# A change to a kernel

A Trainium2 kernel in Tile. Each change is traced through the code before it is run; then its result is given, and at the end why.

## The inputs

From the reference program:

~~~python
D_MODEL = 1024
BATCH = 1
SEQ = 512
DEPTH = 2
N_MIXERS = 2
EXPAND = 2
D_INNER = EXPAND * D_MODEL
M_HEADS = 4
M_HEAD_DIM = D_INNER // M_HEADS
CONV_WIDTH = 4
G_HEADS = 4
G_KEY_DIM = D_INNER // 2
G_KEY_HEAD = G_KEY_DIM // G_HEADS
G_VAL_HEAD = D_INNER // G_HEADS
G_GATE_RANK = 16
G_GATE_TAU = 16.0
G_IN_WIDTH = 2 * G_KEY_DIM + 2 * D_INNER + G_GATE_RANK
CHUNK = 64
NORM_EPS = 1e-6
N_MLSTM_LAYERS = (DEPTH + 1) // 2
N_GLA_LAYERS = DEPTH // 2
kernel_name = 'hybrid_mlstm_gla_sandwich'
_drawn_inputs = setup_inputs
def setup_inputs(seed: int = 0) -> dict:
    key = jax.random.key(seed)
    ks = jax.random.split(key, 24)
    nA, nB, E, D = N_MLSTM_LAYERS, N_GLA_LAYERS, D_INNER, D_MODEL
    def nrm(k, shape, scale=1.0):
        return jax.random.normal(k, shape, jnp.float32) * scale
    f_bias = jnp.linspace(3.0, 6.0, M_HEADS, dtype=jnp.float32)[None, :] + nrm(ks[10], (nA, M_HEADS), 0.1)
    i_bias = nrm(ks[11], (nA, M_HEADS), 0.1)
    return {
        'x': nrm(ks[0], (BATCH, SEQ, D)),
        'pre_norm_w': 1.0 + nrm(ks[1], (DEPTH, D), 0.02),
        'post_norm_w': 1.0 + nrm(ks[2], (DEPTH, D), 0.02),
        'm_w_in': nrm(ks[3], (nA, D, 2 * E), D ** -0.5),
        'm_conv_w': nrm(ks[4], (nA, CONV_WIDTH, E), CONV_WIDTH ** -0.5),
        'm_conv_b': nrm(ks[5], (nA, E), 0.02),
        'm_wq': nrm(ks[6], (nA, M_HEADS, M_HEAD_DIM, M_HEAD_DIM), M_HEAD_DIM ** -0.5),
        'm_wk': nrm(ks[7], (nA, M_HEADS, M_HEAD_DIM, M_HEAD_DIM), M_HEAD_DIM ** -0.5),
        'm_wv': nrm(ks[8], (nA, M_HEADS, M_HEAD_DIM, M_HEAD_DIM), M_HEAD_DIM ** -0.5),
        'm_w_gate': nrm(ks[9], (nA, 3 * E, 2 * M_HEADS), 0.1 * (3 * E) ** -0.5),
        'm_b_gate': jnp.concatenate([i_bias, f_bias], axis=-1),
        'm_norm_w': 1.0 + nrm(ks[12], (nA, E), 0.02),
        'm_skip': 1.0 + nrm(ks[13], (nA, E), 0.02),
        'm_w_out': nrm(ks[14], (nA, E, D), E ** -0.5),
        'g_w_in': nrm(ks[15], (nB, D, G_IN_WIDTH), D ** -0.5),
        'g_w_gate_up': nrm(ks[16], (nB, G_GATE_RANK, G_KEY_DIM), G_GATE_RANK ** -0.5),
        'g_b_gate': nrm(ks[17], (nB, G_KEY_DIM), 0.1),
        'g_norm_w': 1.0 + nrm(ks[18], (nB, E), 0.02),
        'g_w_out': nrm(ks[19], (nB, E, D), E ** -0.5),
    }
def setup_inputs(seed=0):
    import zlib
    import numpy as np
    out = dict(_drawn_inputs(seed))
    spreads = {}
    factors = {}
    for name, (base, spread) in spreads.items():
        noise = np.random.default_rng([zlib.crc32(name.encode()), seed]).standard_normal(out[name].shape)
        drawn = base * np.exp(spread * noise) if base else spread * noise
        out[name] = __import__('jax').numpy.asarray(drawn.astype(out[name].dtype))
    for name, factor in factors.items():
        out[name] = (out[name] * factor).astype(out[name].dtype)
    return out
~~~

## The kernel

This version passes the check below. Parts that the changes do not touch are left out, as marked.

~~~python
from contextlib import ExitStack
import numpy as np
import concourse.bass as bass
import concourse.tile as tile
from concourse import mybir
from concourse._compat import with_exitstack
F32 = mybir.dt.float32
F32R = mybir.dt.float32r
I32 = mybir.dt.int32
AF = mybir.ActivationFunctionType
ALU = mybir.AluOpType
AX = mybir.AxisListType
P = 128
T = 512
D = 1024
E = 2048
KD = D // P
KE = E // P
NH = 4
HT = 4
EPS = 1e-6
NEG = -1.0e30
OFF = [0, 512, 896, 1152]
WID = [512, 384, 256, 128]
SW = 1280
PV_PRE = 0
PV_POST = 16
PV_CW = 32
PV_CB = 96
PV_MNW = 112
PV_SKIP = 128
PV_GB = 144
PV_GNW = 152
PV_BI = 168
PV_BF = 169
NPV = 170
MAX_HALF = 32.0
NT2 = 59
LA = 3
FLA = 2
HLA = 6
NRAW = 3
def exact_scores(nc, A, G, qraw, kraw, sq, masks, tmps, pss, mm, lvl_masks):
    for i in range(2):
        nc.sync.dma_start(masks[i], lvl_masks[i])
    e, sc = tmps
    for h in range(NH):
        nc.vector.memset(A[h], 0.0)
        for lv, half in enumerate([256, 128, 64, 32, 16, 8, 4, 2, 1, 0]):
            for i in range(2):
                g, q, k = (z[2 * h + i] for z in (G, qraw, kraw))
                if half == 0:
                    nc.vector.tensor_copy(sq[i], q)
                    nc.vector.tensor_copy(sq[2 + i], k)
                    continue
                gb = g.rearrange("p (b t) -> p b t", t=2 * half)
                nc.vector.tensor_sub(e.rearrange("p (b t) -> p b t", t=2 * half), gb,
                                     gb[:, :, half - 1:half].broadcast_to(list(gb.shape)))
                nc.scalar.activation(e, e, AF.Abs)
                nc.scalar.activation(e, e, AF.Exp, scale=-1.0 / 16)
                nc.vector.tensor_mul(sq[i], q, e)
                nc.vector.tensor_mul(sq[2 + i], k, e)
            if half >= P:
                for sb in range(4):
                    s0 = sb * P
                    if s0 % (2 * half) >= half:
                        continue
                    t0 = s0 - s0 % (2 * half) + half
                    ps = pss[sb % 2]
                    for i in range(2):
                        mm(ps[:, 0:half], sq[2 + i][:, s0:s0 + P], sq[i][:, t0:t0 + half], i == 0, i == 1)
                    a0 = OFF[sb] + t0 - s0
                    nc.scalar.mul(A[h][:, a0:a0 + half], ps[:, 0:half], 1.0 / 16)
                continue
            m = masks[(lv - 2) // 4][:, (lv - 2) % 4 * P:((lv - 2) % 4 + 1) * P]
            for sb in range(4):
                ps = pss[sb % 2]
                sl = slice(sb * P, (sb + 1) * P)
                for i in range(2):
                    mm(ps[:, 0:P], sq[2 + i][:, sl], sq[i][:, sl], i == 0, i == 1)
                nc.scalar.mul(sc[:, sl], ps[:, 0:P], 1.0 / 16)
                nc.vector.copy_predicated(A[h][:, OFF[sb]:OFF[sb] + P], m, sc[:, sl])
@with_exitstack
def tile_mlstm_gla(ctx, tc, xT, pvec, cst, wg, wgv, w_min, w_qk, w_v, w_mout,
                   w_gqk, w_gr, w_gu, w_gv, w_gz, w_gout, pw, lvl_masks, out):
    nc = tc.nc
    cp = ctx.enter_context(tc.tile_pool(name="cp", bufs=1))
    wp = ctx.enter_context(tc.tile_pool(name="wp", bufs=3))
    tp = ctx.enter_context(tc.tile_pool(name="tp", bufs=1))
    dp = ctx.enter_context(tc.tile_pool(name="dp", bufs=1, space=bass.MemoryType.DRAM))
    pp = ctx.enter_context(tc.tile_pool(name="pp", bufs=1, space=bass.MemoryType.PSUM))
    ctx.enter_context(tc.manual_schedule(engines={mybir.EngineType.PE, mybir.EngineType.Activation,
                                                  mybir.EngineType.DVE}))
    def t2(name, dt=F32):
        return tp.tile([P, T], dt, tag="t2", bufs=NT2, name=name)
    def t2s(name, n, dt=F32):
        return [t2(f"{name}{i}", dt) for i in range(n)]
    def t5(name, dt=F32):
        return tp.tile([P, SW], dt, tag="t5", bufs=7, name=name)
    def psum(name):
        return pp.tile([P, T], F32, tag="ps", bufs=8, name=name)
    def mm(out, lhsT, rhs, start, stop, more=False):
        nc.tensor.matmul(out, lhsT=lhsT, rhs=rhs, start=start, stop=stop, skip_group_check=more)
    HALF = [slice(0, T // 2), slice(T // 2, T)]
    FULL = slice(0, T)
    table = [None]
    def use(name):
        if table[0] != name:
            nc.scalar.preload_act_table_set(name)
            table[0] = name
    LNEXP, SILU = "natural_log_exp_and_others", "silu_and_others"
    def split(hi, lo, src):
        nc.scalar.copy(hi, src)
        nc.vector.tensor_sub(lo, src, hi.bitcast(F32))
    jobs, laters, steps, spare = [], [], [], []
    def job(fn, *srcs, n=1, b=0, la=LA):
        jobs.append((fn, srcs, n, b, la))
    def later(k, fn):
        laters.append([k, fn])
    def load_raw(src):
        raw = wp.tile([P, 1024], F32, tag="raw", name="raw")
        nc.sync.dma_start(raw, src)
        return raw
    def split_chunk(raw, kind):
        if kind == "ring":
            hi = wp.tile([P, 1024], F32R, tag="whi", bufs=4, name="whi")
            lo = wp.tile([P, 1024], F32R, tag="wlo", bufs=4, name="wlo")
        elif kind == "keep":
            hi, lo = t5("khi", F32R)[:, 0:1024], t5("klo", F32R)[:, 0:1024]
        else:
            hi, lo = t2s("khi", 2, F32R), t2s("klo", 2, F32R)
            for i in range(2):
                split(hi[i], lo[i], raw[:, i * T:(i + 1) * T])
            return hi, lo
        split(hi, lo, raw)
        return [hi[:, 0:T], hi[:, T:]], [lo[:, 0:T], lo[:, T:]]
    def part(w, off, n):
        return w[off // T][:, off % T:off % T + n]
    def run_jobs():
        srcs = [x for j in jobs for x in j[1]]
        loads = [(i, x) for i, s in enumerate(srcs) for x in s["loads"]]
        got = [[] for _ in srcs]
        formed, ready = [], []
        n = dict(load=0, live=0)
        def load_some():
            while n["load"] < len(loads):
                i, (ap, home) = loads[n["load"]]
                if home is None and n["live"] == NRAW or home and i > len(ready) + HLA:
                    break
                if home is None:
                    got[i].append(load_raw(ap))
                    n["live"] += 1
                else:
                    got[i].append(home())
                    nc.sync.dma_start(got[i][-1], ap)
                n["load"] += 1
        def form_some():
            while len(formed) < min(len(ready) + 1 + FLA, len(srcs)):
                load_some()
                i = len(formed)
                s = srcs[i]
                if len(got[i]) < len(s["loads"]):
                    break
                formed.append(s["form"](*got[i]) if s["form"] else got[i][0])
                n["live"] -= s["free"][0]
        used = 0
        for fn, ss, steps_n, b, la in jobs:
            used += len(ss)
            while len(ready) < min(used + la, len(srcs)):
                form_some()
                i = len(ready)
                ready.append(split_chunk(formed[i], srcs[i]["kind"]))
                if srcs[i]["after"]:
                    srcs[i]["after"]()
                n["live"] -= srcs[i]["free"][1]
            due = [x for x in laters if x[0] <= 1]
            for x in laters:
                x[0] -= 1
            for x in due:
                laters.remove(x)
                x[1]()
            for _ in range(steps_n):
                if steps:
                    steps.pop(0)()
            for _ in range(b):
                if spare:
                    spare.pop(0)()
            fn(*ready[used - len(ss):used])
        assert not steps and not laters and not spare
        jobs.clear()
    def source(loads, kind="ring", form=None, after=None, free=(0, 1)):
        return dict(loads=loads, kind=kind, form=form, after=after, free=free)
    ring = lambda ap: source([(ap, None)])
    use(SILU)
    xt = t2s("x", KD)
    pv = cp.tile([P, NPV], F32, name="pv")
    nc.scalar.dma_start(pv, pvec)
    def col(i, rows=P):
        return pv[0:rows, i:i + 1]
    raw0 = [wp.tile([P, 1024], F32, tag="raw", name="raw") for _ in range(2)]
    cs = cp.tile([P, 4 * P + 20], F32, name="cs")
    def load_half(i, j):
        sl = slice(j * T, (j + 1) * T)
        nc.sync.dma_start(raw0[i][:, sl], w_min[i][:, sl])
    for k in range(KD):
        nc.sync.dma_start(xt[k], xT[k * P:(k + 1) * P])
        if k < 2:
            load_half(k, 0)
        elif k == 3:
            load_half(0, 1)
            load_half(1, 1)
    nc.sync.dma_start(cs, cst)
    ident = cs[:, 0:P]
    ones_f = cs[:, P:2 * P]
    selg = cs[:, 3 * P:4 * P]
    csr = cp.tile([P, 3 * P + 20], F32R, name="csr")
    ident_r = csr[:, 0:P]
    ones_r = csr[:, P:2 * P]
    mneg_r = csr[:, 2 * P:3 * P]
    sel_r = csr[:, 3 * P:3 * P + 20]
    epst = cp.tile([P, 1], F32, name="epst")
    nc.vector.memset(epst, EPS)
    tiny = cp.tile([P, 1], F32, name="tiny")
    nc.vector.memset(tiny, 1e-37)
    warm = t2("warm", F32R)
    nc.vector.memset(warm.bitcast(F32), 0.0)
    wps = psum("warm")
    for _ in range(9):
        mm(wps, warm[:, 0:P], warm, True, True)
    def rstd_of(accs, n, sl=FULL):
        ps = psum("ssq")[:, sl]
        for i, acc in enumerate(accs):
            mm(ps, ones_f, acc[:, sl], i == 0, i == len(accs) - 1)
        rs = t2("rs")
        use(LNEXP)
        nc.scalar.activation(rs[:, sl], ps, AF.Ln, bias=epst, scale=1.0 / n)
        nc.scalar.activation(rs[:, sl], rs[:, sl], AF.Exp, scale=-0.5)
        return rs
    def add_square(acc, src, sl=FULL, eng=nc.vector):
        sq = t2("sq")
        nc.scalar.square(sq[:, sl], src)
        if acc is None:
            return sq
        eng.tensor_add(acc[:, sl], acc[:, sl], sq[:, sl])
        return acc
    def proj(ps, chunk, rhi, rlo, start=True, stop=True, sl=FULL):
        whi, wlo = chunk
        n = len(rhi)
        for k in range(n):
            wh, wl = part(whi, k * P, P), part(wlo, k * P, P)
            mm(ps, wh, rhi[k][:, sl], start and k == 0, False)
            mm(ps, wh, rlo[k][:, sl], False, False)
            mm(ps, wl, rhi[k][:, sl], False, stop and k == n - 1)
    def natural(pss, chunk, base, lhi, llo, total):
        whi, wlo = chunk
        for kk in range(2):
            k = base + kk
            wh, wl = whi[kk], wlo[kk]
            for st in range(4):
                tb = slice(st * P, (st + 1) * P)
                mm(pss[st], lhi[k][:, tb], wh, k == 0, False)
                mm(pss[st], lhi[k][:, tb], wl, False, False)
                mm(pss[st], llo[k][:, tb], wh, False, k == total - 1)
# ... lines 264 to 266 left out
    def first_mm(i, k):
        (whi, wlo), ps = first[i], fps[i]
        wh, wl = part(whi, k * P, P), part(wlo, k * P, P)
        mm(ps, wh, ghi[k], k == 0, False)
        mm(ps, wh, glo[k], False, False)
        mm(ps, wl, ghi[k], False, k == KD - 1)
    def split_half(raw, hl, i):
        sl = slice(i * T, (i + 1) * T)
        split(hl[0][:, sl], hl[1][:, sl], raw[:, sl])
    wfirst = [[wp.tile([P, 1024], F32R, tag=t, bufs=4, name=t) for t in ("whi", "wlo")] for _ in range(2)]
# ... lines 277 to 296 left out
    uc_d = dp.tile([KE, P, T], F32, name="uc_d")
    gacc = psum("gacc")
    gcount = [0]
    def gate_add(w, hi, lo):
        for r in (hi, lo):
            mm(gacc[0:16, :], w, r, gcount[0] == 0, False)
            gcount[0] += 1
    vg = cp.tile([P, NH, 4, 8], F32, name="vg")
    vmean = cp.tile([P, 4 * NH], F32, name="vmean")
    def v_gate_load(h, g):
        if g < 2 and h == 0:
            st["wv5", g] = t5("wv")
        st["wv", h, g] = st["wv5", g // 2 % 2][:, g % 2 * T:(g % 2 + 1) * T]
        nc.sync.dma_start(st["wv", h, g], wgv[h, g:g + 1, :].broadcast_to([P, T]))
    def v_gate(h, g, i):
        j, w, o = t2("vp"), st["wv", h, g], vg[:, h, i, g:g + 1]
        if (g + i) % 2 and (h < NH - 1 or g < 4):
            nc.gpsimd.tensor_mul(j, V[h][i], w)
            later(2, lambda: nc.scalar.activation(j, j, AF.Copy, accum_out=o))
        else:
            nc.vector.scalar_tensor_tensor(j, V[h][i], 1.0, w, op0=ALU.mult, op1=ALU.mult, accum_out=o)
        if i == 3 and g + 4 < 8:
            v_gate_load(h, g + 4)
    def v_gates(h):
        for g in (0, 1, 2, 3):
            v_gate_load(h, g)
        spare.extend([lambda g=g, i=i: v_gate(h, g, i) for g in range(8) for i in range(4)])
    def v_gates_end():
        for h in range(1, NH):
            nc.vector.tensor_add(vg[:, 0], vg[:, 0], vg[:, h])
        for i in range(4):
            mm(gacc[0:8, i * P:(i + 1) * P], vg[:, 0, i, :], ident, False, i == 3)
    A = [None] * NH
    V = [None] * NH
    st = {}
    uh, ul, ch, cl, q, kq = ({} for _ in range(6))
    def u_split(n, src):
        uh[n], ul[n] = t2("uhi", F32R), t2("ulo", F32R)
        split(uh[n], ul[n], src)
# ... lines 336 to 341 left out
        def act():
            uc = t2("uc")
            use(SILU)
            nc.scalar.activation(uc, c, AF.Silu)
            ch[n], cl[n] = t2("chi", F32R), t2("clo", F32R)
            split(ch[n], cl[n], uc)
            us = t2("us")
            nc.scalar.mul(us, uc, col(PV_SKIP + n))
            nc.sync.dma_start(uc_d[n], us)
        later(1, act)
    def u_scaled(ns, pss):
        us = t2s("u32", len(ns))
        for u, ps in zip(us, pss):
            nc.vector.tensor_mul(u, ps, st["rsx"])
        for n, u in zip(ns, us):
            u_split(n, u)
        steps.extend([lambda n=n, u=u: u_conv(n, u) for n, u in zip(ns, us)])
    def h_step(ks):
        hs = t2s("hf", len(ks))
        for k, hf in zip(ks, hs):
            nc.vector.scalar_tensor_tensor(hf, xt[k], col(PV_PRE + k), st["rsx"], op0=ALU.mult, op1=ALU.mult)
        for k, hf in zip(ks, hs):
            split(hhi[k], hlo[k], hf)
# ... lines 365 to 386 left out
    def v_evac(h, pss):
        V[h] = t2s(f"V{h}", 4)
        for i in range(4):
            nc.scalar.activation(V[h][i], pss[i], AF.Copy, accum_out=vmean[:, 4 * h + i:4 * h + i + 1])
        c = vmean[:, 4 * h:4 * h + 4]
        nc.vector.tensor_scalar_mul(c, c, -1.0 / T)
        v_gates(h)
    def v_job(h, c):
        def run(chunk):
            if c == 0:
                st["v"] = [psum("v") for _ in range(4)]
            pss = st["v"]
            natural(pss, chunk, 2 * c, [uh[4 * h + i] for i in range(4)], [ul[4 * h + i] for i in range(4)], 4)
            if c == 1:
                later(1, lambda: v_evac(h, pss))
        job(run, ring(w_v[2 * h + c]), n=1, b=4)
# ... lines 403 to 416 left out
            def gates():
                for e in range(2):
                    n = 4 * h + 2 * c + e
                    gate_add(wgr[:, 16 * which + n, :], *d[n])
            later(2 if h else 3, gates)
        job(run, ring(w_qk[which, 2 * h + c]), n=1, b=(1, 4, 4, 6)[h])
    def score(h):
        A[h] = t5(f"A{h}")
        for sb in range(4):
            ps = psum("sc")
# ... lines 427 to 441 left out
        def run(chunk):
            ps = psum("z")
            proj(ps, chunk, *((ghi, glo) if early else (hhi, hlo)))
            def evac():
                zs[i] = t2(f"z{i}")
                if early:
                    nc.vector.tensor_mul(zs[i], ps, st["rsx"])
                else:
                    nc.scalar.copy(zs[i], ps)
                raw_z.append(i)
            later(1, evac)
        job(run, ring(w_min[16 + i]), n=n, b=b)
    def silu_z():
        use(SILU)
        for i in raw_z:
            nc.scalar.activation(zs[i], zs[i], AF.Silu)
        raw_z.clear()
# ... lines 459 to 473 left out
    br = tp.tile([P, T], F32R, tag="br", name="br")
    ac = cp.tile([P, 4 * R16], F32, name="ac")
    g = {}
    def rows(name):
        g[name] = t2(name)[0:R16, :]
        return g[name]
    def gates1():
        v_gates_end()
        nc.vector.memset(br.bitcast(F32), 0.0)
        nc.vector.memset(rows("zr"), 0.0)
        nc.scalar.copy(rows("gs"), gacc[0:16, :])
# ... lines 485 to 505 left out
    def gates3():
        nc.scalar.copy(br[0:16, :], g["bb"])
        nc.scalar.copy(br[64:80, :], g["mrow"])
        nc.vector.tensor_sub(br[32:48, :], g["bb"], br[0:16, :].bitcast(F32))
        nc.vector.tensor_sub(br[96:112, :], g["mrow"], br[64:80, :].bitcast(F32))
        aps = psum("aps")
        for sb in range(4):
            nc.tensor.transpose(aps[:, sb * R16:(sb + 1) * R16], g["ar"][:, sb * P:(sb + 1) * P],
                                ident[0:R16, 0:R16])
        nc.vector.tensor_copy(ac, aps[:, 0:4 * R16])
    yhi, ylo = [None] * KE, [None] * KE
    S, VS, EM = {}, {}, {}
    def split_scores(h):
        S[h] = t5("shi", F32R), t5("slo", F32R)
        split(*S[h], A[h])
    W = {}
    def decay(h):
        use(LNEXP)
        W[h] = t5("w")
        for sb in range(4):
            ps = psum("dm")
# ... lines 527 to 536 left out
    def weigh(h):
        nc.vector.tensor_mul(A[h], A[h], W[h])
    def split_v(h):
        VS[h] = t2s("vhi", 4, F32R), t2s("vlo", 4, F32R)
        for i in range(4):
            hi, lo = VS[h][0][i], VS[h][1][i]
            vm = vmean[:, 4 * h + i:4 * h + i + 1]
            nc.scalar.activation(hi, V[h][i], AF.Identity, bias=vm)
            nc.vector.scalar_tensor_tensor(lo, V[h][i], vm, hi.bitcast(F32), op0=ALU.add, op1=ALU.subtract)
    def attend(ps, h, vt):
        vs = slice(vt * P, (vt + 1) * P)
        (shi, slo), (vhi, vlo) = S[h], VS[h]
        for sb in range(4):
            o = ps[:, sb * P:T]
            sl = slice(OFF[sb], OFF[sb] + WID[sb])
            mm(o, vhi[sb][:, vs], shi[:, sl], sb == 0, False)
            mm(o, vhi[sb][:, vs], slo[:, sl], False, False)
            mm(o, vlo[sb][:, vs], shi[:, sl], False, sb == 3)
# ... lines 555 to 578 left out
    def m_scale(h):
        HC[h] = t2s("hc", 4)
        for vt in range(4):
            n = 4 * h + vt
            nc.vector.scalar_tensor_tensor(HC[h][vt], NUM[h][vt], col(PV_MNW + n), zs[n], op0=ALU.mult, op1=ALU.mult)
    def load_uc(n):
        st["uc", n] = t2("ucr")
        nc.sync.dma_start(st["uc", n], uc_d[n])
    def m_skip(h):
        for vt in range(4):
            n = 4 * h + vt
            if vt < 2:
                load_uc(n + 2)
            nc.gpsimd.tensor_mul(zs[n], st["uc", n], zs[n])
    def m_rstd(h):
        ps = psum("ssq")
        mm(ps, ones_f, ACC[h], True, True)
        rs = t2("rs")
        use(LNEXP)
        nc.vector.scalar_tensor_tensor(rs, ps, 1.0 / T, E2[h], op0=ALU.mult, op1=ALU.add)
        nc.scalar.activation(rs, rs, AF.Ln, bias=tiny)
        nc.scalar.activation(rs, rs, AF.Exp, scale=-0.5)
        st["rs", h] = rs
    def g_rstd(h):
        st["rs", h] = rstd_of([ACC[h]], T)
    def m_y(h, vts):
        for vt in vts:
            nc.vector.tensor_mul(HC[h][vt], HC[h][vt], st["rs", h])
        for vt in vts:
            nc.vector.tensor_add(HC[h][vt], HC[h][vt], zs[4 * h + vt])
    def y_split(h, vts):
        for vt in vts:
            n = 4 * h + vt
            yhi[n], ylo[n] = t2(f"yhi{n}", F32R), t2(f"ylo{n}", F32R)
            split(yhi[n], ylo[n], HC[h][vt])
# ... lines 614 to 642 left out
    OUT = {}
    NF = 3
    KP = KD // 2
    def pair(t):
        return t.rearrange("p (a t) -> p a t", a=2)
    def out_full(n, mid=None):
        def run(chunk):
            for half in range(2):
                OUT["ps", n, half] = psum("op")[:, HALF[half]]
                proj(OUT["ps", n, half], chunk, yhi[0:8], ylo[0:8], True, False, HALF[half])
                if mid and half == 0:
                    mid()
        job(run, ring(w_mout[2 * n]))
    def out_job(n, c, half, after=None):
        sl = HALF[half]
        def run(chunk):
# ... lines 659 to 664 left out
            if c == 1:
# ... lines 666 to 668 left out
                nc.scalar.mul(pair(OUT["o", half, n // 2])[:, n % 2, :], ps, col(PV_POST + n))
            if after:
                after()
        job(run, ring(w_mout[2 * n + c]))
    def residual(half):
        sl = HALF[half]
        xr = {}
        def load(k):
            if k < KP:
                xr[k] = t2("xr")
                nc.sync.dma_start(pair(xr[k]), x_rows(k, half))
        def rstd():
            rs = rstd_of([OUT["acc", half]], D, sl)
            OUT["rs", half] = rs[:, sl].unsqueeze(1).broadcast_to([P, 2, T // 2])
            load(0)
            load(1)
        def add(k):
            o = lambda i: OUT["o", half, i]
            if k < KP:
                nc.vector.tensor_mul(pair(o(k)), pair(o(k)), OUT["rs", half])
            if k > 1:
                x1_done(k - 2, pair(o(k - 2)), half)
            if 1 <= k <= KP:
                nc.vector.tensor_add(o(k - 1), o(k - 1), xr[k - 1])
                load(k + 1)
        return rstd, add
    def out_stage(early, after_half, done=0, ahead=0):
        for n in range(done, NF):
            out_full(n, early if n == done else None)
        for n in range(NF, NF + ahead):
            out_job(n, 0, 0)
        for half in range(2):
            for n in range(KD):
                if n >= NF + ahead * (half == 0):
                    out_job(n, 0, half)
                out_job(n, 1, half, after_half if (n, half) == (0, 1) else None)
# ... lines 705 to 714 left out
    x1_d = dp.tile([4, P, D], F32, name="x1_d")
    ghi2, glo2 = [None] * KD, [None] * KD
    def x_rows(k, half):
        return xT[2 * k * P:2 * (k + 1) * P, HALF[half]].rearrange("(a p) t -> p a t", p=P)
    acc2 = {}
    def x1_done(kp, x1, half):
# ... lines 721 to 733 left out
        def turn():
            ps, xn = psum("xt"), t2("xn")
            for j in range(2):
                for i in range(2):
                    nc.tensor.transpose(ps[:, (2 * j + i) * P:(2 * j + i + 1) * P],
                                        x1[:, i, j * P:(j + 1) * P], ident)
            nc.scalar.copy(xn, ps)
            nc.sync.dma_start(x1_d[2 * half:2 * half + 2, :, kp * 256:(kp + 1) * 256].rearrange("j p c -> p j c"),
                              xn.rearrange("p (j c) -> p j c", j=2))
        later(2, turn)
    def after_half0():
        rstd, add = residual(0)
        steps.append(rstd)
        for k in range(KP + 2):
            steps.extend([lambda k=k: add(k), lambda: None])
# ... lines 749 to 752 left out
    def gla_weights(i, part):
        if i + part == 0:
            wgrr = st["wgrr"] = t2("wgrr")[:, 0:128].rearrange("p (a b) -> p a b", b=16)
            nc.sync.dma_start(wgrr, w_gr)
            st["wg5"] = t5("wrst", F32R), t5("guw", F32R)
        wr, gw = st["wg5"]
        if part:
# ... lines 760 to 762 left out
            nc.vector.tensor_sub(guw[i][64:96], gur[64:96], guw[i][64:96].bitcast(F32))
            return
        wrst[i] = wr[:, 384 * i:384 * (i + 1)].rearrange("p (k a b c) -> p k a b c", k=4, a=3, b=2)
        gur = st["gur"] = t2("gur")
# ... lines 767 to 772 left out
    rst = tp.tile([96, T], F32R, tag="br", name="rst")
    rs1 = cp.tile([P, T], F32, name="rs1")
    rcol = cp.tile([P, 4], F32, name="rcol")
    def low_rank(half):
        sl = HALF[half]
        ps = psum("rps")[0:96, sl]
        for k in range(KD):
            lw = wrst[k // 4][:, k % 4].rearrange("p a b c -> p (a b c)")
            mm(ps, lw, ghi2[k][:, sl], k == 0, False)
            mm(ps, lw, glo2[k][:, sl], False, k == KD - 1)
        st["rps", half] = ps
    def low_rank_evac(half):
        sl = HALF[half]
        r = t2("r")[0:96, sl]
        nc.vector.tensor_mul(r, st["rps", half], rs1[0:96, sl])
        nc.scalar.copy(rst[:, sl], r)
        nc.vector.tensor_sub(rst[32:64, sl], r[32:64], rst[32:64, sl].bitcast(F32))
    def pre_rstd(half):
        sl = HALF[half]
        ps = psum("ssq")[:, sl]
        for i in range(2):
            mm(ps, ones_f, pair(acc2[half])[:, i, :], i == 0, i == 1)
        use(LNEXP)
        nc.scalar.activation(rs1[:, sl], ps, AF.Ln, bias=epst, scale=1.0 / D)
        nc.scalar.activation(rs1[:, sl], rs1[:, sl], AF.Exp, scale=-0.5)
    def rstd_columns():
        ps = psum("rc")
        for i in range(4):
            nc.tensor.transpose(ps[:, i * P:(i + 1) * P], rs1[:, i * P:(i + 1) * P], ident)
        nc.vector.tensor_copy(rcol, ps.rearrange("p (a b) -> p a b", b=P)[:, :, 0])
    G = [None] * 8
    nref = cp.tile([P, 8], F32, name="nref")
    psc, nsc, pbi, nbi = (cp.tile([P, 8], F32, name=f"gx{i}") for i in range(4))
# ... lines 806 to 827 left out
    def gqk(which, j, chunk, sl=FULL):
        raw = (qraw, kraw)[which]
        if raw[j] is None:
            raw[j] = t2("qkraw")
        ps = psum("gqk")[:, sl]
        proj(ps, chunk, ghi2, glo2, True, True, sl)
        return lambda: nc.vector.tensor_mul(raw[j][:, sl], ps, rs1[:, sl])
    def gscale(which, j):
        e = t2("e")
        use(LNEXP)
        if which == 0:
            nc.scalar.activation(e, G[j], AF.Exp, scale=psc[:, j:j + 1], bias=pbi[:, j:j + 1])
        else:
            nc.scalar.activation(e, G[j], AF.Exp, scale=nsc[:, j:j + 1], bias=nbi[:, j:j + 1])
        if j < 4 and sqk[j // 2] is None:
            sqk[j // 2] = t2s(f"sqk{j // 2}", 4)
        nc.vector.tensor_mul(sqk[j // 2 % 2][2 * which + j % 2], (qraw, kraw)[which][j], e)
    def gscore(h):
        sq = sqk[h % 2]
        A[h] = t5(f"GA{h}")
        for sb in range(4):
            ps = psum("gsc")
            o = ps[:, 0:WID[sb]]
            for i in range(2):
                mm(o, sq[2 + i][:, sb * P:(sb + 1) * P], sq[i][:, sb * P:T], i == 0, i == 1)
            nc.scalar.mul(A[h][:, OFF[sb]:OFF[sb] + WID[sb]], o, 1.0 / 16)
            d = A[h][:, OFF[sb]:OFF[sb] + P]
            nc.gpsimd.affine_select(d, d, pattern=[[1, P]], compare_op=ALU.is_ge, fill=0.0, base=0,
                                    channel_multiplier=-1)
    kept = {}
    def kept_a(w, j, kind, la=LA):
        def run(chunk):
            kept[w, j] = chunk
            later(1, gqk(w, j, chunk, HALF[0]))
        job(run, source([(w_gqk[w, j], None)], kind), n=2, la=la)
    def kept_b(w, j):
        job(lambda: later(2, gqk(w, j, kept[w, j], HALF[1])))
    head = [(0, 0), (1, 0), (0, 1), (1, 1), (0, 2)]
    job(lambda: pre_rstd(0), n=0)
    kept_a(*head[0], "keep")
    job(lambda: (rstdB(), steps.extend([lambda k=k: addB(k) for k in range(KP + 2)])), n=0)
    kept_a(*head[1], "keep")
    kept_a(*head[2], "keep2")
    job(lambda: low_rank(0), n=2)
    kept_a(*head[3], "keep2", 1)
    kept_a(*head[4], "keep2", 0)
    job(lambda: low_rank_evac(0), n=8, la=0)
    job(lambda: low_rank(1), la=0)
    kept_b(*head[0])
    job(lambda: pre_rstd(1))
    job(lambda: low_rank_evac(1))
    kept_b(*head[1])
    kept_b(*head[2])
    job(lambda: gate_up(0))
    kept_b(*head[3])
    job(lambda: gate_up(1))
    kept_b(*head[4])
    job(rstd_columns)
    def full_qk(w, j, after):
        def run(chunk):
            ev = gqk(w, j, chunk)
            later(1, lambda: (ev(), after and after()))
        job(run, ring(w_gqk[w, j]))
    rest = [(w, j) for h in range(NH) for w, j in ((0, 2 * h), (1, 2 * h), (0, 2 * h + 1), (1, 2 * h + 1))
            if (w, j) not in head]
    todo = [lambda: gate_up(2), lambda: (gscale(0, 0), gscale(1, 0)), lambda: gate_up(3),
            lambda: (gscale(0, 1), gscale(1, 1))]
    for j in range(2, 8):
        if j + 2 < 8:
            todo.append(lambda j=j: gate_up(j + 2))
        if j % 2 == 0:
            todo.append(lambda j=j: gscore(j // 2 - 1))
        if j < 7:
            todo.append(lambda j=j: (gscale(0, j), gscale(1, j)))
    for i, (w, j) in enumerate(rest):
        a, b = len(todo) * i // len(rest), len(todo) * (i + 1) // len(rest)
        full_qk(w, j, lambda fs=todo[a:b]: [f() for f in fs])
    def gv_job(h, c):
        def run(chunk):
            if c == 0:
                st["gv", h] = [psum("gv") for _ in range(4)]
            pss = st["gv", h]
            natural(pss, chunk, 2 * c, ghi2, glo2, 8)
            if c == 3:
                def evac():
                    VS[h] = t2s("gvhi", 4, F32R), t2s("gvlo", 4, F32R)
                    for i in range(4):
                        hi, lo = VS[h][0][i], VS[h][1][i]
                        nc.scalar.activation(hi, pss[i], AF.Identity, scale=rcol[:, i:i + 1])
                        nc.vector.scalar_tensor_tensor(lo, pss[i], rcol[:, i:i + 1], hi.bitcast(F32),
                                                       op0=ALU.mult, op1=ALU.subtract)
                later(1, evac)
        job(run, ring(w_gv[h, c]))
    mx = cp.tile([P, 1], F32, name="mx")
    mx1 = cp.tile([1, 1], F32, name="mx1")
    wide = cp.tile([1, 1], I32, name="wide")
    def range_test():
        mxp = psum("mxp")
        nc.tensor.transpose(mxp[0:1, 0:P], mx, ident)
        nc.vector.reduce_max(mx1, mxp[0:1, 0:P], axis=AX.X)
        nc.vector.tensor_scalar(wide, mx1, scalar1=MAX_HALF, scalar2=None, op0=ALU.is_gt)
    def branch():
        pss = [psum("lv") for _ in range(2)]
        for ps in pss:
            nc.vector.memset(ps[:, 0:1], 0.0)
        flag = nc.values_load(wide[0:1, 0:1], min_val=0, max_val=1)
        with tc.If(flag):
            exact_scores(nc, A, G, qraw, kraw, sqk[0], [t.bitcast(I32) for t in sqk[1][0:2]], sqk[1][2:4],
                         pss, mm, lvl_masks)
        table[0] = None
    def g_att(h):
        pt = t2s("pt", 4)
        acc = None
        for vt in range(4):
            n = 4 * h + vt
            ps = psum("o")
            attend(ps, h, vt)
            nc.vector.scalar_tensor_tensor(pt[vt], ps, col(PV_GNW + n), zs[n], op0=ALU.mult, op1=ALU.mult)
            acc = add_square(acc, ps)
        HC[h], ACC[h] = pt, acc
    def g_y(h, vt):
        n = 4 * h + vt
        y = HC[h][vt]
        nc.vector.tensor_mul(y, y, st["rs", h])
        if h < 2:
            Y[0, n] = y
            nc.gpsimd.tensor_sub(y[:, HALF[1]], y[:, HALF[1]], y[:, HALF[0]])
        else:
            Y[1, n - 8] = y
    def gz_job(n):
        def run(chunk):
            ps = psum("gz")
            proj(ps, chunk, ghi2, glo2)
            zs[n] = t2(f"gz{n}")
            nc.vector.tensor_mul(zs[n], ps, rs1)
            def act():
                use(SILU)
                nc.scalar.activation(zs[n], zs[n], AF.Silu)
            later(1, act)
        job(run, ring(w_gz[n]))
    job(lambda: nc.vector.reduce_max(mx, nref, axis=AX.X), n=0)
    gz_job(0)
    job(lambda: (range_test(), gscale(0, 7), gscale(1, 7)))
    gz_job(1)
    job(lambda: gscore(NH - 1))
    gz_job(2)
    job(branch)
    gz_job(3)
    for c in range(4):
        gv_job(0, c)
    job(lambda: split_scores(0))
    for h in range(NH):
        if h + 1 < NH:
            for c in range(4):
                gv_job(h + 1, c)
        if h == NH - 1:
            job(lambda: [operand("2", k, Y[1, k]) for k in range(4)], n=0)
            job(lambda: [combine(k, nc.gpsimd) for k in range(4)], n=0)
        job(lambda h=h: g_att(h))
        if h + 1 < NH:
            gz_job(4 * h + 4)
            job(lambda h=h: (g_rstd(h), split_scores(h + 1)), n=0)
            for i in range(1, 4):
                gz_job(4 * h + 4 + i)
                job(lambda h=h, i=i: (g_y(h, i - 1), g_y(h, 3) if i == 3 else None))
                if h == 2:
                    job(lambda i=i: [operand("1", k, Y[0, k]) for k in range((0, 2, 5)[i - 1], (2, 5, 8)[i - 1])], n=0)
    OPS, Y = {}, {}
    def operand(name, k, src):
        OPS[name, k] = t2("yhi", F32R), t2("ylo", F32R)
        split(*OPS[name, k], src)
    def combine(k, eng):
        y1, y2 = Y[0, k], Y[1, k]
        a, b = HALF
        eng.tensor_sub(y1[:, b], y2[:, b], y1[:, b])
        eng.tensor_sub(y1[:, a], y1[:, b], y1[:, a])
        eng.tensor_sub(y2[:, a], y2[:, a], y1[:, b])
    def operand4(c):
        OPS["4", c] = t2("yhi", F32R), t2("ylo", F32R)
        for i in range(2):
            split(*(z[:, HALF[i]] for z in OPS["4", c]), Y[1, 2 * c + i][:, HALF[0]])
    def block(name, k):
        what, half = {"P1": ("1", 0), "P5": ("1", 1), "P2": ("2", 0), "P3": ("2", 1),
                      "P7": ("3", 0), "P6": ("3", 1), "P4": ("4", k % 2)}[name]
        return [z[:, HALF[half]] for z in OPS[what, k // 2 if what == "4" else k]]
    bank, sums, parts = {}, {}, {}
    def product(name, to, chunks, tb, c0=0):
        if (to, tb) not in bank:
            bank[to, tb] = psum("op")
        ps = bank[to, tb]
        for c, (whi, wlo) in enumerate(chunks):
            for i in range(2):
                k = 2 * (c0 + c) + i
                yh, yl = (z[:, tb * P:(tb + 1) * P] for z in block(name, k))
                more = name in ("P6", "P7", "P4", "P3")
                mm(ps, yh, whi[i], k == 0 and not more, False, more)
                mm(ps, yh, wlo[i], False, False, more)
                mm(ps, yl, whi[i], False, k == 7, more)
    sm, raw11, raw12 = ([None] * 4 for _ in range(3))
    sub = nc.gpsimd.tensor_sub
    def p1(c):
        def f(a11):
            raw11[c] = a11
            return a11
        return source([(w_gout[0, 0, c], None)], form=f, free=(0, 0))
    def p5(c):
        def f(a21, a22):
            nc.gpsimd.tensor_add(a21, a21, a22)
            sm[c] = a21
            return a21
        def to_s2():
            sub(sm[c], sm[c], raw11[c])
        return source([(w_gout[1, 0, c], lambda: t5("sm")[:, 0:1024]), (w_gout[1, 1, c], None)], form=f,
                      after=to_s2, free=(1, 1))
    def p2(c):
        def f(a12):
            raw12[c] = a12
            return a12
        def to_s4():
            sub(raw12[c], raw12[c], sm[c])
        return source([(w_gout[0, 1, c], None)], form=f, after=to_s4, free=(0, 0))
    def p7(c):
        def f(a22):
            sub(a22, a22, sm[c])
            return a22
        return source([(w_gout[1, 1, c], None)], form=f)
    SRC = {"P1": p1, "P5": p5, "P2": p2, "P7": p7, "P3": lambda c: source([], form=lambda: raw12[c]),
           "P6": lambda c: source([], form=lambda: sm[c], free=(0, 0)),
           "P4": lambda c: source([(w_gout[1, 1, c], None)], "t2")}
    TO = {"P1": "a", "P6": "a", "P7": "a", "P4": "a", "P5": "c", "P3": "c", "P2": "d"}
    def prod_job(name, c, n=1):
        def run(chunk):
            for tb in range(2):
                product(name, TO[name], [chunk], tb, c)
            if c == 3:
                later(1, AFTER[name])
        job(run, SRC[name](c), n=n)
    def keep_copy(name, to):
        for tb in range(2):
            sums[name, tb] = t2(name)
            nc.scalar.copy(sums[name, tb], bank[to, tb])
    ssq = cp.tile([P, 8], F32, name="ssq")
    rso = cp.tile([P, 4], F32, name="rso")
    res = {}
    def load_res(r):
        for m in range(2):
            res[r, m] = t2("xr")
            nc.sync.dma_start(res[r, m], x1_d[r, :, m * T:(m + 1) * T])
    def part_sum(r, m, src):
        junk = t2("sq")
        nc.scalar.activation(junk, src, AF.Square, accum_out=ssq[:, 2 * r + m:2 * r + m + 1])
    def part_scale(r, m, src, eng):
        if (r, m) not in parts:
            parts[r, m] = t2("o")
        eng.tensor_mul(parts[r, m], src, st["pw"][:, m * T:(m + 1) * T])
    def out_part(r, m, to, name, tb):
        parts[r, m] = t2("o")
        nc.vector.tensor_add(parts[r, m], bank[to, tb], sums[name, tb])
        part_sum(r, m, parts[r, m])
        part_scale(r, m, parts[r, m], nc.gpsimd)
    def row_done(r):
        c = rso[:, r:r + 1]
        use(LNEXP)
        nc.vector.tensor_add(c, ssq[:, 2 * r:2 * r + 1], ssq[:, 2 * r + 1:2 * r + 2])
        nc.scalar.activation(c, c, AF.Ln, bias=epst, scale=1.0 / D)
        nc.scalar.activation(c, c, AF.Exp, scale=-0.5)
        for m in (0, 1):
            o = parts[r, m]
            nc.vector.scalar_tensor_tensor(o, o, c, res[r, m], op0=ALU.mult, op1=ALU.add)
            nc.sync.dma_start(out[r * P:(r + 1) * P, m * T:(m + 1) * T], o)
    def after_p6():
        keep_copy("u2", "a")
        st["pw"] = t5("pw")[:, 0:D]
        nc.sync.dma_start(st["pw"], pw.broadcast_to([P, D]))
    def after_p7():
        for tb in range(2):
            out_part(2 + tb, 1, "a", "e5", tb)
    def after_p3():
        for tb in range(2):
            out_part(2 + tb, 0, "c", "u2", tb)
        row_done(2)
        row_done(3)
    AFTER = {"P1": lambda: keep_copy("e1", "a"), "P5": lambda: keep_copy("e5", "c"), "P6": after_p6,
             "P2": lambda: [out_part(tb, 0, "d", "e1", tb) for tb in range(2)], "P7": after_p7, "P3": after_p3}
    def tail_y(v):
        g_y(NH - 1, v)
        g_y(NH - 1, v + 1)
        for k in (4 + v, 5 + v):
            operand("2", k, Y[1, k])
    for c in range(4):
        prod_job("P1", c, n=2)
        prod_job("P5", c, n=2)
        if c == 0:
            job(lambda: (g_rstd(NH - 1), steps.extend(
                [lambda: tail_y(0), lambda: tail_y(2)]
                + [lambda k=k: (combine(k, nc.vector), combine(k + 1, nc.vector)) for k in (4, 6)]
                + [lambda k=k: (operand("3", k, Y[0, k]), operand("3", k + 1, Y[0, k + 1])) for k in range(0, 8, 2)]
                + [lambda c=c: operand4(c) for c in range(4)])), n=0)
    for name, c in (("P2", 0), ("P3", 0), ("P2", 1), ("P3", 1), ("P2", 2), ("P3", 2), ("P6", 0), ("P6", 1), ("P6", 2),
                    ("P6", 3), ("P2", 3), ("P7", 0), ("P7", 1), ("P7", 2), ("P7", 3)):
        prod_job(name, c)
    job(lambda: [load_res(r) for r in (2, 3)], n=0)
    prod_job("P3", 3)
    job(lambda: [load_res(r) for r in (0, 1)], n=0)
    hold = []
    def last_row(r):
        part_sum(r, 1, bank["a", r])
        part_scale(r, 1, bank["a", r], nc.vector)
        row_done(r)
    for c in range(4):
        job(lambda chunk, c=c: (hold.append(chunk), product("P4", "a", [chunk], 0, c)), SRC["P4"](c), n=2)
    job(lambda: (product("P4", "a", hold, 1), last_row(0), last_row(1)), n=13)
    run_jobs()
def _host(inputs):
    a = {k: np.ascontiguousarray(np.asarray(v)) for k, v in inputs.items()}
    cc = np.ascontiguousarray
    out = {}
    out["xT"] = cc(a["x"].reshape(T, D).T)
    pm = lambda v: v.reshape(-1, P).T
    c1 = lambda v: np.concatenate([np.repeat(v, 4), np.zeros(P - 16, np.float32)])[:, None]
    bg = a["m_b_gate"].reshape(8)
    out["pvec"] = cc(np.concatenate([
        pm(a["pre_norm_w"]), pm(a["post_norm_w"]), pm(a["m_conv_w"]), pm(a["m_conv_b"]),
        pm(a["m_norm_w"]), pm(a["m_skip"]), pm(a["g_b_gate"]), pm(a["g_norm_w"]),
        c1(bg[:4]), c1(bg[4:])], axis=1))
    cst = np.zeros((P, 4 * P + 20), np.float32)
    cst[:, 0:P] = np.eye(P)
    cst[:, P:2 * P] = 1.0
    s, t = np.meshgrid(np.arange(P), np.arange(P), indexing="ij")
    cst[:, 2 * P:3 * P] = np.where(t < s, NEG, 0.0)
    for h in range(4):
        for sb in range(4):
            j = 4 * h + sb
            for base in (0, 8):
                cst[base + h, 3 * P + j] = 1.0
                cst[base + 4 + h, 3 * P + 16 + j] = 1.0
            cst[j, 3 * P + 32:3 * P + 36] = (np.arange(4) >= sb)
            cst[j, 4 * P + j] = 1.0
            cst[32 + j, 4 * P + j] = 1.0
        cst[64 + 4 * h, 4 * P + 16 + h] = 1.0
        cst[96 + 4 * h, 4 * P + 16 + h] = 1.0
    out["cst"] = cst
    mg = a["m_w_gate"].reshape(48, P, 8)
    out["wg"] = cc(mg[:32].transpose(1, 0, 2))
    out["wgv"] = cc(a["m_w_gate"].reshape(3, 4, 512, 8)[2].transpose(0, 2, 1))
    wv = a["m_wv"].reshape(4, 512, 512)
    colc = lambda w, kt, n: cc(w.reshape(kt, P, w.shape[1] // n, n).transpose(2, 1, 0, 3).reshape(-1, P, kt * n))
    rowc = lambda w: cc(w.reshape(w.shape[0] // 256, 2, P, w.shape[1]).transpose(0, 2, 1, 3).reshape(-1, P, 1024))
    out["w_min"] = colc(a["m_w_in"].reshape(D, 2 * E), 8, P)
    out["w_qk"] = np.stack([np.concatenate([colc(a[n].reshape(4, 512, 512)[h], 4, 256) for h in range(4)])
                            for n in ("m_wq", "m_wk")])
    out["w_v"] = np.concatenate([rowc(wv[h]) for h in range(4)])
    outc = lambda w: cc(w.reshape(2, 8, P, 8, P).transpose(3, 0, 2, 1, 4).reshape(16, P, 1024))
    out["w_mout"] = outc(a["m_w_out"].reshape(E, D))
    gw = a["g_w_in"].reshape(D, 6160)
    out["w_gqk"] = np.stack([colc(gw[:, 0:1024], 8, P), colc(gw[:, 1024:2048], 8, P)])
    out["w_gr"] = cc(gw[:, 6144:].reshape(8, P, 16).transpose(1, 0, 2))
    out["w_gu"] = cc(a["g_w_gate_up"].reshape(16, 1024))
    out["w_gv"] = np.stack([rowc(cc(gw[:, 2048 + 512 * h:2048 + 512 * (h + 1)])) for h in range(4)])
    out["w_gz"] = colc(gw[:, 4096:6144], 8, P)
    out["w_gout"] = cc(a["g_w_out"].reshape(2, 4, 2, P, 2, T).transpose(4, 0, 1, 3, 2, 5).reshape(2, 2, 4, P, 1024))
    out["pw"] = cc(a["post_norm_w"][1:2])
    lm = np.zeros((8, P, P), np.int32)
    for i, half in enumerate([64, 32, 16, 8, 4, 2, 1]):
        lm[i] = (s // (2 * half) == t // (2 * half)) & (s % (2 * half) < half) & (t % (2 * half) >= half)
    lm[7] = s == t
    out["lvl_masks"] = lm.reshape(2, 4, P, P).transpose(0, 2, 1, 3).reshape(2, P, 4 * P)
    return {k: cc(v) for k, v in out.items()}
_INS = ["xT", "pvec", "cst", "wg", "wgv", "w_min", "w_qk", "w_v", "w_mout",
        "w_gqk", "w_gr", "w_gu", "w_gv", "w_gz", "w_gout", "pw", "lvl_masks"]
def kernel(**inputs):
    import concourse.bacc as bacc
    from concourse.bass_utils import run_bass_kernel_spmd
    host = _host(inputs)
    nc = bacc.Bacc("TRN2", target_bir_lowering=False, num_devices=1)
    arrays, args = {}, []
    for name in _INS:
        arr = host[name]
        arrays[f"in_{name}"] = arr
        args.append(nc.dram_tensor(f"in_{name}", arr.shape, mybir.dt.from_np(arr.dtype), kind="ExternalInput").ap())
    args.append(nc.dram_tensor("out_dram", (T, D), F32, kind="ExternalOutput").ap())
    with tile.TileContext(nc) as tc:
        tile_mlstm_gla(tc, *args)
    r = run_bass_kernel_spmd(nc, [arrays], core_ids=[0])
    return np.ascontiguousarray(r.results[0]["out_dram"]).reshape(1, T, D)
~~~

## The check

Each version is built for the chip and then run in the instruction-level simulator with its race detector on. The run must end, and the outputs must be finite and agree with the reference within bounds. A version can fail by a data race, a semaphore race, a deadlock, NaN or inf, wrong values, a read of memory that it has not written, or a refusal by the build. The simulator fills memory that was never written with NaN and refuses most reads of bytes that still belong to an earlier tile. Tile gives a tile its slot at its first write; tiles of one tag take their slots in the order in which the code first writes them, while other ready work may be reordered; a deadlock over slots is found when the kernel is built.

## Change 1, to the kernel above

~~~diff
--- before.py
+++ after.py
@@ -1029,7 +1029,7 @@
         def f(a11):
             raw11[c] = a11
             return a11
-        return source([(w_gout[0, 0, c], None)], form=f, free=(0, 0))
+        return source([(w_gout[0, 0, c], lambda: t5("a11")[:, 0:1024])], form=f, free=(0, 0))
     def p5(c):
         def f(a21, a22):
             nc.gpsimd.tensor_add(a21, a21, a22)
@@ -1038,7 +1038,7 @@
         def to_s2():
             sub(sm[c], sm[c], raw11[c])
         return source([(w_gout[1, 0, c], lambda: t5("sm")[:, 0:1024]), (w_gout[1, 1, c], None)], form=f,
-                      after=to_s2, free=(1, 1))
+                      after=to_s2, free=(1, 0))
     def p2(c):
         def f(a12):
             raw12[c] = a12
@@ -1115,8 +1115,8 @@
         for k in (4 + v, 5 + v):
             operand("2", k, Y[1, k])
     for c in range(4):
-        prod_job("P1", c, n=2)
-        prod_job("P5", c, n=2)
+        prod_job("P1", c)
+        prod_job("P5", c)
         if c == 0:
             job(lambda: (g_rstd(NH - 1), steps.extend(
                 [lambda: tail_y(0), lambda: tail_y(2)]
~~~

### Trace

1. The hunks, in order.
   - `p1`: the load of a11 gets the home `lambda: t5("a11")[:, 0:1024]`. It moves from tag "raw" (3 slots) to tag "t5" (`bufs=7`), with four more t5 tiles. `free` stays (0, 0).
   - `p5`: `free` goes from (1, 1) to (1, 0). Only `n["live"]` is touched.
   - The prod_job loop: `n=2` becomes the default `n=1` for the P1 and P5 jobs. This changes the pace at which `steps` is drained.

2. Does the raw count still balance? P1 now adds nothing to live, because `load_some` increments only where `home is None`. P5 adds one for a22, and its form frees one. P2 adds one and frees none, and P3 on the same raw12 frees one by the default (0, 1). P7 and P4 add one and free one. The balance closes, and live never exceeds NRAW = 3.

3. Is a11 legal in its new home? The tile is [P, 1280] F32, sliced to 1024 columns. The DMA writes it, `split` reads it as `raw`, and `to_s2` reads it through `raw11[c]`. Sizes and dtype agree, and it is written under that name before any read.

4. Do the slower steps arrive in time? After P5(0), 2 + 2 + 4 + 4 = 12 steps are queued. P1(1) through P5(3) drain six: both tail_y, both combine and two of the "3" steps. P2(0) and P3(0) drain the other two "3" steps, and the following four jobs drain operand4. P2(0) reads "2", whose k = 4..7 come from the first two steps. P6(0) is the seventh P2/P3/P6 job and reads "3", complete by P3(0). P4 comes much later. `steps` is empty well before the assert. This closes.

5. How early are the new t5 tiles first written? Let P1(0) be source s. Then gv(3,0..3) are s-8..s-5, gz12..gz15 are s-4..s-1, P5(0) is s+1, P1(1) is s+2, P5(1) is s+3, P1(2) is s+4 and P5(2) is s+5. A home load is allowed while `i > len(ready) + HLA` is false, with HLA = 6. Each job first fills ready to used + 3.

6. The fill in job gv(3,2), used = s-5, at len(ready) = s-3: live holds s-3, s-2 and s-1. Next are a11(0) (home) and sm(0) (home). Then a22(0) needs raw with live 3, so the loop breaks. Two t5 tiles are requested.

7. The fill in job gv(3,3), at len(ready) = s-2: live is 2, and a22(0) makes it 3. a11(1) at s+2 and sm(1) at s+3 are both within s+4, so both homes are issued. a22(1) blocks. Four t5 tiles are requested, all before g_att(2).

8. The fill in job gz12, used = s-3, at len(ready) = s-1: live is 2, and a22(1) makes it 3. a11(2) at s+4 and sm(2) at s+5 are within s+5, so both are issued. a22(2) blocks; forming s+1 then frees a22(0), but that inner loop ends there. Ready becomes s, so no P1 or P5 source has been split. Six t5 tiles now exist: a11(0..2) and sm(0..2).

9. What comes next on the same tag? The n=0 job after gz12 runs `split_scores(3)`, whose line is `S[h] = t5("shi", F32R), t5("slo", F32R)`, followed by `split(*S[h], A[h])`. A[3] was written by gscore(3) and is still to be read, so it holds a slot. S[2] is released by g_att(2), already issued, and A[0..2] were split earlier. So 1 (A[3]) + 6 (a11, sm) = 7 of 7 slots. shi and slo need two more.

10. Can any of the seven be released first? A[3] waits for `split_scores(3)`, which needs shi and slo. a11(0) is read by its split, which is code on ACT and DVE after `split_scores(3)`. Both engines are listed in `manual_schedule`, so they keep the written order. The a11 tiles also last until `to_s2` at P5's split. sm(0..2) wait for `to_s2` and later P6. Could shi be written before the a11(2) load? No: tiles of one tag take slots in the code's first-write order, and a11(2) and sm(2) come before shi. The cycle is shut: shi waits for a slot, its holders wait for instructions behind shi.

11. Cross-check against the version before. There a11(0) and a22(0) both counted as live beside s-1, so at len(ready) = s-1 only sm(0) had a t5 slot. A[3] + sm(0) + shi + slo = 4 slots, which fits. The raw limit had throttled the home loads, and the diff weakens that throttle.

12. Weighing: live counts, shapes and step pacing close. The t5 order gives six early tiles plus A[3] ahead of shi and slo. That holds on every schedule and does not depend on timing. The forecast is a deadlock over t5 slots, found when the kernel is built.

Verdict before the run: it deadlocks (chance of passing: 4 in 100).

### Result

The version deadlocked.

~~~text
DeadlockException: Deadlock detected!
Tile raw_8703 (needed by I-8704, InstDMACopy from kernel.py::122) is waiting for a slot of tag 'raw' (without tag= or offset=, a tile's tag is its name) of pool 'wp' (bufs=3); all of that tag's slots are held by raw_8433, raw_8482, raw_8649.
Tile shi_8381 (needed by I-8383, InstTensorCopy from kernel.py::113) is waiting for a slot of tag 't5' of pool 'tp' (bufs=7); all of that tag's slots are held by GA3_6190, a11_8183, a11_8217, a11_8338, sm_8185, sm_8219, sm_8340.
If the tiles on a line above must be live at the same time, raise bufs= for their tag or give some of them another tag.
  line 1209, in kernel: with tile.TileContext(nc) as tc:
~~~

## Trying a fix

Steps 8 to 10 found it: shi_8381 is step 9's request, and GA3_6190, three a11 and three sm tiles are the seven holders of 't5'. The line on raw_8703 follows from the stalled splits. HLA must now throttle the homes, since NRAW no longer does so early enough.

~~~diff
--- before.py
+++ after.py
@@ -39,5 +39,5 @@
 LA = 3
 FLA = 2
-HLA = 6
+HLA = 3
 NRAW = 3
 def exact_scores(nc, A, G, qraw, kraw, sq, masks, tmps, pss, mm, lvl_masks):
~~~

With HLA = 3 the fill in job gz12 stops at s+2, so A[3], a11(0), sm(0), a11(1), shi and slo take six slots. The next homes use A[3]'s slot, then a11(0)'s, then those that g_att(3) frees, and the count stays at seven. FLA needs only s+2 ahead, so forming still finds its loads. Slower steps could disturb t2 order; printed counts stay below 59. Chance of passing: 86 in 100.

The patched version passed the check.

The run confirms that the build no longer deadlocks and that the outputs agree; the patched version was not run on a chip. It cures the fault and gives up home-load lead. "FLA needs only s+2 ahead" is wrong for gz12: forming reaches `len(ready)` + 2 = s+1 there. The list of slots for the next homes leaves out the seventh slot, still free after six: sm(1) and a11(2) take that one and A[3]'s, and sm(2) follows in a11(0)'s, so the count peaks at seven. "HLA must now throttle" is too strong: the message offers more `bufs`. By the count HLA = 4 fits too, at exactly seven, but no run tested it.

## Why change 1 failed

The deciding rule comes from the check's statement: tiles of one tag are first written in code order, so a prefetched home stands before any later request on its tag. If the holders are released only by work behind that request, no schedule helps. Before the change, `n["live"] == NRAW` protected these lines, because a11 was counted as a raw load and stopped the loader early.

On a chip. The build stops while the instructions are being ordered, so no program exists and nothing reaches a chip.

The trace in hindsight. The forecast was right. Steps 6 to 10 decided it, and they hold.

Recounted: the source offsets s-8 to s+5; two, four and six t5 tiles at len(ready) = s-3, s-2 and s-1; 1 + 6 = 7 slots; 12 queued steps, all drained by P3(2); and 4 slots in the version before. The message settles whether any of the seven could be released first, the question of step 10.

The raw line of the message was not forecast; step 2 bounds live at 3, which agrees with three raw holders. The patched version passed with the new accounting and the slower steps left in place, so neither hid a second fault that the check reports.

To carry over. When a prefetched load moves from a counted ring to another tag, recount how far the loader now runs ahead, and list which tiles of the new tag it writes before a later first write on that tag whose completion frees the current holders.
